# A change to a kernel

A Trainium2 kernel in Tile. Each change is traced through the code before it is run; then its result is given, and at the end why.

## The inputs

From the reference program:

~~~python
D_MODEL = 2048
BATCH = 1
SEQ = 512
DEPTH = 1
N_MIXERS = 4
Q_BLOCK = 128
EPS = 1e-6
FOX_HEADS = 16
FOX_HEAD_DIM = D_MODEL // FOX_HEADS
LRU_WIDTH = 2688
LRU_BLOCKS = 16
LRU_BLOCK_DIM = LRU_WIDTH // LRU_BLOCKS
CONV_WIDTH = 4
LRU_C = 8.0
SB_HEADS = 16
SB_HEAD_DIM = D_MODEL // SB_HEADS
MLSTM_HEADS = 4
MLSTM_QK_DIM = D_MODEL // 2 // MLSTM_HEADS
MLSTM_V_DIM = D_MODEL // MLSTM_HEADS
MLSTM_CHUNK = 64
MLSTM_M_INIT = -1e30
D_FF = 4 * D_MODEL
kernel_name = 'interleaved_fox_rglru_stickbreak_mlstm_trunk'
_drawn_inputs = setup_inputs
def setup_inputs(seed: int = 0) -> dict:
    key = jax.random.key(seed)
    ks = jax.random.split(key, 24)
    n0, n1, n2, n3 = _n_of(0), _n_of(1), _n_of(2), _n_of(3)
    D, W, NB, bd = D_MODEL, LRU_WIDTH, LRU_BLOCKS, LRU_BLOCK_DIM
    x = jax.random.normal(ks[0], (BATCH, SEQ, D), jnp.float32)
    norm_g = 1.0 + 0.02 * jax.random.normal(ks[1], (DEPTH, 4, D), jnp.float32)
    mlp_w1 = _dense(ks[2], (DEPTH, D, D_FF), D)
    mlp_w2 = _dense(ks[3], (DEPTH, D_FF, D), D_FF)
    fox_w_in = _dense(ks[4], (n0, D, 3 * D + FOX_HEADS), D)
    fox_b_f = 3.0 + 0.1 * jax.random.normal(ks[5], (n0, FOX_HEADS), jnp.float32)
    fox_w_out = _dense(ks[6], (n0, D, D), D)
    lru_w_in = _dense(ks[7], (n1, D, 2 * W), D)
    lru_conv_w = _dense(ks[8], (n1, CONV_WIDTH, W), CONV_WIDTH)
    lru_conv_b = 0.01 * jax.random.normal(ks[9], (n1, W), jnp.float32)
    lru_w_r = _dense(ks[10], (n1, NB, bd, bd), bd)
    lru_b_r = 0.01 * jax.random.normal(ks[11], (n1, W), jnp.float32)
    lru_w_i = _dense(ks[12], (n1, NB, bd, bd), bd)
    lru_b_i = 0.01 * jax.random.normal(ks[13], (n1, W), jnp.float32)
    a_c = jax.random.uniform(ks[14], (n1, W), jnp.float32, minval=0.9, maxval=0.999)
    p = a_c ** (1.0 / LRU_C)
    lru_lambda = jnp.log(p) - jnp.log1p(-p)
    lru_w_out = _dense(ks[15], (n1, W, D), W)
    sb_w_in = _dense(ks[16], (n2, D, 3 * D), D)
    sb_w_out = _dense(ks[17], (n2, D, D), D)
    mlstm_w_in = _dense(ks[18], (n3, D, 3 * D + 2 * MLSTM_HEADS), D)
    mlstm_b_if = jnp.stack([-1.0 + 0.1 * jax.random.normal(ks[19], (n3, MLSTM_HEADS), jnp.float32),
                            3.0 + 0.1 * jax.random.normal(ks[20], (n3, MLSTM_HEADS), jnp.float32)], axis=1)
    mlstm_head_g = 1.0 + 0.02 * jax.random.normal(ks[21], (n3, D), jnp.float32)
    mlstm_w_out = _dense(ks[22], (n3, D, D), D)
    return {'x': x, 'norm_g': norm_g, 'mlp_w1': mlp_w1, 'mlp_w2': mlp_w2,
            'fox_w_in': fox_w_in, 'fox_b_f': fox_b_f, 'fox_w_out': fox_w_out,
            'lru_w_in': lru_w_in, 'lru_conv_w': lru_conv_w, 'lru_conv_b': lru_conv_b,
            'lru_w_r': lru_w_r, 'lru_b_r': lru_b_r, 'lru_w_i': lru_w_i, 'lru_b_i': lru_b_i,
            'lru_lambda': lru_lambda, 'lru_w_out': lru_w_out,
            'sb_w_in': sb_w_in, 'sb_w_out': sb_w_out,
            'mlstm_w_in': mlstm_w_in, 'mlstm_b_if': mlstm_b_if, 'mlstm_head_g': mlstm_head_g,
            'mlstm_w_out': mlstm_w_out}
def setup_inputs(seed=0):
    import zlib
    import numpy as np
    out = dict(_drawn_inputs(seed))
    spreads = {}
    factors = {}
    for name, (base, spread) in spreads.items():
        noise = np.random.default_rng([zlib.crc32(name.encode()), seed]).standard_normal(out[name].shape)
        drawn = base * np.exp(spread * noise) if base else spread * noise
        out[name] = __import__('jax').numpy.asarray(drawn.astype(out[name].dtype))
    for name, factor in factors.items():
        out[name] = (out[name] * factor).astype(out[name].dtype)
    return out
~~~

## The kernel

This version passes the check below. Parts that the changes do not touch are left out, as marked.

~~~python
import math
from contextlib import ExitStack
import concourse.bass as bass
import concourse.tile as tile
from concourse import mybir
from concourse.masks import make_identity
from concourse._compat import with_exitstack
F32 = mybir.dt.float32
F32R = mybir.dt.float32r
AF = mybir.ActivationFunctionType
ALU = mybir.AluOpType
AX = mybir.AxisListType
P = 128
S = 512
D = 2048
H = 16
DFF = 8192
KT = D // P
FT = DFF // P
TT = S // P
NC = D // 512
NPLACE = KT + 2
SLOT = 7 * 256
NRING = 8
WBASE = NRING * 2 * SLOT
NCOL = WBASE + 4 * SLOT
ABASE = NPLACE * 1024
NPAIR = FT // 2
NSTR = NPAIR - 2
CHUNK = 6
WARM = 9
EPS = 1e-6
NEG = -3.0e38
@with_exitstack
def fox_layer(ctx, tc, xT, x, wq, wk, wv, wf, wo, w1p, w1s, w2s, w2p, gcol, grow, bf, out):
    nc = tc.nc
    cpool = ctx.enter_context(tc.tile_pool(name="cpool", bufs=1))
    wpool = ctx.enter_context(tc.tile_pool(name="wpool", bufs=3))
    ps_acc = ctx.enter_context(tc.tile_pool(name="ps_acc", bufs=4, space=bass.MemoryType.PSUM))
    ps_att = ctx.enter_context(tc.tile_pool(name="ps_att", bufs=4, space=bass.MemoryType.PSUM))
    dpool = ctx.enter_context(tc.tile_pool(name="dpool", bufs=1, space=bass.MemoryType.DRAM))
    opr = cpool.tile([P, NCOL], F32R, name="opr")
    def psum_acc(name):
        return ps_acc.tile([P, 512], F32, tag="acc", name=name)
    def psum_att(name):
        return ps_att.tile([P, 512], F32, tag="att", name=name)
    bank = [0]
    def psum(name):
        bank[0] += 1
        return psum_acc(name) if bank[0] % 8 in (1, 2, 3, 4) else psum_att(name)
    def f32(ap):
        return ap.bitcast(F32)
    def raw_tile(name):
        return wpool.tile([P, 2048], F32, tag="raw", name=name)
    wplace = [-1]
    def load_split(src, name, pieces=1, between=None):
        wplace[0] += 1
        at = WBASE + wplace[0] % 3 * 2048
        raw = raw_tile(f"raw_{name}")
        hi, lo = opr[:, at:at + 1024], opr[:, at + 1024:at + 2048]
        n = 1024 // pieces
        for i in range(pieces):
            c = slice(i * n, (i + 1) * n)
            if between:
                between(i)
            nc.sync.dma_start(raw[:, c], src[:, c])
            nc.scalar.copy(hi[:, c], raw[:, c])
            nc.vector.tensor_tensor(out=lo[:, c], in0=raw[:, c], in1=f32(hi[:, c]), op=ALU.subtract)
        return hi, lo
    def mm3(o, a, b, start, stop):
        nc.tensor.matmul(o, a[0], b[0], start=start, stop=False)
        nc.tensor.matmul(o, a[0], b[1], start=False, stop=False)
        nc.tensor.matmul(o, a[1], b[0], start=False, stop=stop)
    def act_pair():
        place[0] += 1
        i = place[0] % NPLACE * 1024
        return opr[:, i:i + 512], opr[:, i + 512:i + 1024]
    def att_op(at, n):
        return opr[:, ABASE + at:ABASE + at + n], opr[:, ABASE + at + n:ABASE + at + 2 * n]
    def part_mean(ssq, n, pool, name):
        s = pool.tile([P, n], F32, tag=f"pm_{n}", name=f"s_{name}", bufs=2)
        nc.vector.tensor_reduce(s, ssq, axis=AX.X, op=ALU.add)
        nc.vector.tensor_scalar(out=s, in0=s, scalar1=0.25 / D, scalar2=0.25 * EPS, op0=ALU.mult, op1=ALU.add)
        return s
    def rsqrt_mean(r, last, part, pool, n, name):
        v = pool.tile([P, n], F32, tag=f"rs_v{n}", name=f"v_{name}", bufs=2)
        y = pool.tile([P, n], F32, tag=f"rs_y{n}", name=f"y_{name}", bufs=2)
        nc.vector.scalar_tensor_tensor(out=v, in0=last, scalar=0.25 / D, in1=part, op0=ALU.mult, op1=ALU.add)
        if n == 1:
            nc.scalar.activation(y, last, AF.Sqrt, bias=part, scale=0.25 / D)
        else:
            nc.scalar.activation(y, v, AF.Sqrt)
        nc.vector.reciprocal(r, y)
        nc.vector.tensor_tensor(out=v, in0=v, in1=r, op=ALU.mult)
        nc.vector.tensor_tensor(out=v, in0=v, in1=y, op=ALU.add)
        nc.vector.reciprocal(r, v)
    def to_row(col, pool, name):
        ps = psum_att(f"row_{name}")
        for t in range(TT):
            dg = pool.tile([P, P], F32, tag="dg", name=f"dg_{name}_{t}", bufs=2)
# ... lines 101 to 103 left out
    ones = cpool.tile([P, P], F32, name="ones")
    nc.vector.memset(ones, 1.0)
    gc = cpool.tile([P, 2, KT], F32, name="gc")
    nc.scalar.dma_start(gc, gcol)
    bft = cpool.tile([H, 1], F32, name="bft")
    nc.gpsimd.dma_start(bft, bf)
    ident = cpool.tile([P, P], F32, name="ident")
    make_identity(nc, ident)
    place = [-1]
    def load_sqrt():
        t = cpool.tile([P, 1], F32, tag="sqt", name="sqt")
        nc.scalar.activation(t, ones[:, 0:1], AF.Sqrt)
# ... lines 116 to 119 left out
    r0col = cpool.tile([P, TT], F32, name="r0col")
    ccol = cpool.tile([P, TT, H], F32, name="ccol")
    cumd = dpool.tile([H, S], F32, name="cumd")
    od = dpool.tile([H, P, S], F32, name="od")
    with ExitStack() as att:
        vp = att.enter_context(tc.tile_pool(name="vp", bufs=1))
        rrow = vp.tile([P, S], F32, name="rrow")
        rq = vp.tile([P, S], F32, name="rq")
        cum = vp.tile([H, S], F32, name="cum")
        xg = []
        def v_units(g, before=None):
# ... lines 131 to 144 left out
            def evac():
# ... lines 146 to 152 left out
                v32 = vp.tile([P, 512], F32, tag="v32", name=f"v32_{g}")
# ... lines 154 to 156 left out
        with ExitStack() as st:
            sp = st.enter_context(tc.tile_pool(name="sp", bufs=2))
            sacc = sp.tile([P, S], F32, tag="sacc", name="sacc", bufs=1)
            wft = sp.tile([P, KT, H], F32, tag="wft", name="wft", bufs=1)
            wfs = sp.tile([P, KT, 48], F32R, tag="wfs", name="wfs", bufs=1)
            def prep_x(k):
                xr = sp.tile([P, S], F32, tag="xr", name=f"xr_{k}", bufs=4)
# ... lines 164 to 176 left out
                else:
                    sq = sp.tile([P, S], F32, tag="sq", name=f"sq_{k}")
# ... lines 179 to 186 left out
            eps4 = sp.tile([P, TT], F32, tag="eps4", name="eps4", bufs=1)
# ... lines 188 to 197 left out
            def small(name):
                return sp.tile([H, S], F32, tag="sm", name=name, bufs=4)
# ... lines 200 to 217 left out
        ap_ = att.enter_context(tc.tile_pool(name="ap_", bufs=1))
        def proj(h):
            res = {}
            def unit(which, hb):
                def go():
# ... lines 223 to 231 left out
                    if hb == 1:
                        t = ap_.tile([P, S], F32, tag=which + "32", name=f"{which}32_{h}")
# ... lines 234 to 241 left out
        def attention(h, res, vs, v32):
            hl = h % 4
            lg, pts = [], []
            def scores():
                cb = ap_.tile([P, S], F32, tag="cb", name=f"cb_{h}", bufs=2)
                nc.sync.dma_start(cb, cumd[h, :].partition_broadcast(P))
                nm = ap_.tile([P, TT], F32, tag="nm", name=f"nm_{h}", bufs=2)
                den = ap_.tile([P, TT], F32, tag="den", name=f"den_{h}", bufs=2)
                for i in range(TT):
# ... lines 251 to 256 left out
                    L = ap_.tile([P, n], F32, tag=f"L{i}", name=f"L_{h}_{i}")
# ... lines 258 to 263 left out
                rd = ap_.tile([P, TT], F32, tag="rd", name=f"rd_{h}", bufs=2)
# ... lines 265 to 267 left out
            def turn():
                for j in range(TT):
                    n = S - j * P
                    ps = psum_att(f"t_{h}_{j}")
                    for i in range(j, TT):
                        nc.tensor.transpose(ps[:, (i - j) * P:(i - j + 1) * P], lg[i][:, j * P:(j + 1) * P], ident)
                    if j == TT - 1:
                        t = ap_.tile([P, P], F32, tag="pt3", name=f"pt3_{h}")
                        nc.scalar.copy(t, ps[:, :n])
                        pts.append(t)
                    else:
                        th, tl = att_op(6144 + (0, 1024, 1792)[j], n)
                        nc.scalar.copy(th, ps[:, :n])
                        nc.vector.tensor_tensor(out=tl, in0=ps[:, :n], in1=f32(th), op=ALU.subtract)
                        pts.append((th, tl))
            def values():
                ps = psum_att(f"o_{h}")
                c = slice(hl * P, (hl + 1) * P)
                for j in range(TT - 1):
                    mm3(ps[:, j * P:], [vv[:, c] for vv in vs[j]], pts[j], j == 0, False)
                nc.tensor.matmul(ps[:, (TT - 1) * P:], v32[:, c], pts[TT - 1], start=False, stop=True)
                o = ap_.tile([P, S], F32, tag="o32", name=f"o32_{h}", bufs=4)
                nc.scalar.copy(o, ps)
                nc.sync.dma_start(od[h], o)
# ... lines 292 to 322 left out
        def split_o(h):
            o = ap_.tile([P, S], F32, tag="o32", name=f"o_{h}", bufs=4)
# ... lines 325 to 330 left out
        def out_unit(py, c, kb, ts=range(TT)):
# ... lines 332 to 348 left out
    AOF = [1, 6, 0, 4, 3, 5, 2]
    def t8_combine(z):
        nc.vector.tensor_tensor(out=z[:, 4:6], in0=z[:, 1:3], in1=z[:, 0:1].to_broadcast([P, 2, 256]), op=ALU.add)
        nc.vector.scalar_tensor_tensor(out=z[:, 6], in0=z[:, 4], scalar=-1.0, in1=z[:, 2], op0=ALU.mult, op1=ALU.subtract)
        nc.vector.tensor_tensor(out=z[:, 7], in0=z[:, 3], in1=z[:, 6], op=ALU.subtract)
    def split7(z, at):
        hi, lo = slots(at, 7), slots(at + SLOT, 7)
        nc.scalar.copy(hi, z[:, 1:8])
        nc.vector.tensor_tensor(out=lo, in0=z[:, 1:8], in1=f32(hi), op=ALU.subtract)
        return hi, lo
    def slots(at, n):
        return opr[:, at:at + n * 256].rearrange("p (n c) -> p n c", c=256)
    tplace = [0]
    def load_seven(src, name):
        raw = raw_tile(f"raw_{name}").rearrange("p (n c) -> p n c", c=256)
        nc.sync.dma_start(raw[:, 0:4], src)
        t8_combine(raw)
        tplace[0] += 1
        return split7(raw, WBASE + tplace[0] % 2 * 2 * SLOT)
    def mm3b(o, a, b, start, stop):
        nc.tensor.matmul(o, a[0], b[0], start=start, stop=False, skip_group_check=True)
        nc.tensor.matmul(o, a[0], b[1], start=False, stop=False, skip_group_check=True)
        nc.tensor.matmul(o, a[1], b[0], start=False, stop=stop, skip_group_check=True)
    RA = 8 * 10 * 256
    def xop(p, i):
        if i < 2:
            at, step = RA + p * 1024 + i * 256, 512
        else:
            at, step = p * 2560 + (i - 2) * 256, 1280
        return opr[:, at:at + 256], opr[:, at + step:at + step + 256]
    ssq = cpool.tile([P, TT, NC], F32, name="ssq")
    ssx = cpool.tile([P, TT, NC], F32, name="ssx")
    r1 = cpool.tile([P, TT], F32, name="r1")
    r2 = cpool.tile([P, TT], F32, name="r2")
    x2d = dpool.tile([P, TT, D], F32, name="x2d")
    hd = dpool.tile([NPAIR, P, 1024], F32, name="hd")
    md = dpool.tile([4, P, 7, 512], F32, name="md")
    halves = [range(0, TT // 2), range(TT // 2, TT)]
    ph = []
    with ExitStack() as trs:
        tr = trs.enter_context(tc.tile_pool(name="tr", bufs=1, reuse_waits="tile"))
        ybig = {}
        for t in (2, 3, 0, 1):
            for cc in range(2):
                ybig[t, cc] = tr.tile([P, 1024], F32, tag=f"yg{t}", name=f"yg_{t}_{cc}", bufs=2)
        yg = {(t, c): ybig[t, c // 2][:, c % 2 * 512:(c % 2 + 1) * 512] for t in range(TT) for c in range(NC)}
        g1 = {}
        def load_g1(c):
            g1[c] = tr.tile([P, 512], F32, tag="g1", name=f"g1_{c}", bufs=2)
            nc.gpsimd.dma_start(g1[c], grow[0, c * 512:(c + 1) * 512].partition_broadcast(P))
        def evac_y(py, c, ts):
            for t in ts:
                nc.vector.tensor_tensor(out=yg[t, c], in0=py[t], in1=g1[c], op=ALU.mult)
                nc.scalar.activation(py[t], py[t], AF.Square, accum_out=ssq[:, t, c:c + 1])
        def norm1(hf):
            ts = slice(2 * hf, 2 * hf + 2)
            rsqrt_mean(r1[:, ts], ssq[:, ts, NC - 1], part1[:, ts], cpool, 2, f"r1_{hf}")
        def residual(hf, c, on_pool):
            for t in halves[hf]:
                xx = tr.tile([P, 512], F32, tag="xt", name=f"xt_{c}_{t}", bufs=2)
                cs = slice(c * 512, (c + 1) * 512)
                nc.gpsimd.dma_start(xx, x[t * P:(t + 1) * P, cs])
                y, r = yg[t, c], r1[:, t:t + 1]
                if on_pool:
                    nc.gpsimd.tensor_scalar(out=y, in0=y, scalar1=r, scalar2=None, op0=ALU.mult)
                    nc.gpsimd.tensor_tensor(out=y, in0=y, in1=xx, op=ALU.add)
                else:
                    nc.vector.scalar_tensor_tensor(out=y, in0=y, scalar=r, in1=xx, op0=ALU.mult, op1=ALU.add)
                nc.sync.dma_start(x2d[:, t, cs], y)
                nc.scalar.activation(xx, y, AF.Square, accum_out=ssx[:, t, c:c + 1])
        def norm2(hf):
            ts = slice(2 * hf, 2 * hf + 2)
            part = part_mean(ssx[:, ts, 0:NC - 1], 2, cpool, f"r2_{hf}")
            rsqrt_mean(r2[:, ts], ssx[:, ts, NC - 1], part, cpool, 2, f"r2_{hf}")
            for c in (0, 2, 1, 3):
                for t in halves[hf]:
                    nc.scalar.activation(yg[t, c], yg[t, c], AF.Copy, scale=r2[:, t:t + 1])
        def turn(hf, p):
            ps = psum_att(f"xT_{hf}_{p}")
            for i, k in enumerate((p + 8, p)):
                for n, t in enumerate(halves[hf]):
                    nc.tensor.transpose(ps[:, 256 * i + n * P:256 * i + (n + 1) * P], yg[t, k // 4][:, k % 4 * P:(k % 4 + 1) * P], ident)
            if hf == 0:
                for i, k in enumerate((p + 8, p)):
                    hi, lo = xop(p, i)
                    g = gc[:, 1, k:k + 1]
                    src = ps[:, 256 * i:256 * (i + 1)]
                    nc.scalar.activation(hi, src, AF.Copy, scale=g)
                    nc.vector.scalar_tensor_tensor(out=lo, in0=src, scalar=g, in1=f32(hi), op0=ALU.mult, op1=ALU.subtract)
                return None
            x4 = tr.tile([P, 1024], F32, tag="yg0", name=f"x4_{p}", bufs=2)
            for i, k in enumerate((p + 8, p)):
                nc.scalar.activation(x4[:, 512 + 256 * i:768 + 256 * i], ps[:, 256 * i:256 * (i + 1)], AF.Copy, scale=gc[:, 1, k:k + 1])
            at = p * 2560
            nc.scalar.copy(opr[:, at:at + 512], x4[:, 512:1024])
            nc.vector.tensor_tensor(out=opr[:, at + 1280:at + 1792], in0=x4[:, 512:1024], in1=f32(opr[:, at:at + 512]), op=ALU.subtract)
            return x4
        def mix(p, x4):
            at = RA + p * 1024
            z = x4.rearrange("p (n c) -> p n c", c=256)
            nc.vector.tensor_tensor(out=x4[:, 0:512], in0=f32(opr[:, at:at + 512]), in1=f32(opr[:, at + 512:at + 1024]), op=ALU.add)
            m4 = tr.tile([P, 1024], F32, tag="yg1", name=f"m4_{p}", bufs=2)
            m = m4.rearrange("p (n c) -> p n c", c=256)
            nc.vector.tensor_tensor(out=m[:, 0:2], in0=z[:, 1:3], in1=z[:, 3:4].to_broadcast([P, 2, 256]), op=ALU.subtract)
            nc.vector.tensor_tensor(out=m[:, 2], in0=m[:, 1], in1=z[:, 1], op=ALU.add)
            nc.vector.tensor_tensor(out=m[:, 3], in0=z[:, 0], in1=m[:, 2], op=ALU.subtract)
            return m4
        def split_mix(p, m4):
            hi, lo = opr[:, p * 2560 + 256:p * 2560 + 1280], opr[:, p * 2560 + 1536:p * 2560 + 2560]
            nc.scalar.copy(hi, m4)
            nc.vector.tensor_tensor(out=lo, in0=m4, in1=f32(hi), op=ALU.subtract)
        load_g1(0)
        evac_y(py0, 0, range(TT))
        for c in range(1, NC - 1):
# ... lines 463 to 466 left out
            evac_y(py, c, range(TT))
        part1 = part_mean(ssq[:, :, 0:NC - 1], TT, cpool, "r1")
        load_g1(NC - 1)
        py = [psum_acc(f"py_{NC - 1}_{t}") for t in range(TT)]
        for hf in range(2):
            for kb in range(8):
                out_unit(py, NC - 1, kb, halves[hf])
                if hf == 1:
                    if kb == 0:
                        norm1(0)
                        for c in range(NC):
                            residual(0, c, c % 2 == 1)
                        norm2(0)
                    if kb >= 6:
                        for p in range(4 * kb - 24, 4 * kb - 20):
                            turn(0, p)
            evac_y(py, NC - 1, halves[hf])
        ph = [psum_acc(f"ph_{f}") for f in range(4)]
        def plain(hf, p):
            w = load_split(w1p[p], f"a{hf}_{p}")
            cols = slice(256 * hf, 256 * (hf + 1))
# ... lines 488 to 496 left out
        for p in range(8):
            plain(0, p)
            if p == 0:
                norm1(1)
                for c in range(NC):
                    residual(1, c, c == 1)
                norm2(1)
        x4, m4 = {}, {}
        for p in range(3):
            x4[p] = turn(1, p)
            if p < 2:
                m4[p] = mix(p, x4[p])
        for p in range(8):
            plain(1, p)
            split_mix(p, m4[p])
            if p + 2 < 8:
                m4[p + 2] = mix(p + 2, x4[p + 2])
            if p + 3 < 8:
                x4[p + 3] = turn(1, p + 3)
    with ExitStack() as w1s_:
        w1pool = w1s_.enter_context(tc.tile_pool(name="w1pool", bufs=2, reuse_waits="tile"))
        def square(h4, src, n):
            if src is not None:
                nc.scalar.activation(h4, src, AF.Relu)
            nc.scalar.activation(h4, h4, AF.Square)
            nc.gpsimd.dma_start(hd[n], h4)
        for n in range(2):
            h4 = w1pool.tile([P, 1024], F32, tag="h4", name=f"h4_{n}")
            for fh in range(2):
                for hf, i in enumerate(((2, 0), (1, 3))[fh]):
                    nc.scalar.activation(h4[:, i * 256:(i + 1) * 256], ph[2 * n + fh][:, hf * 256:(hf + 1) * 256], AF.Relu)
            square(h4, None, n)
        WHERE = [(0, 0), (3, 1), (1, 1), (0, 1), (2, 0), (1, 0), (3, 0)]
        FIRST = {0: 0, 1: 2, 2: 4, 3: 1}
        def evac_seven(b, n):
            ev = w1pool.tile([P, 7, 256], F32, tag="ev", name=f"ev_{n}")
            s1 = w1pool.tile([P, 1, 256], F32, tag="s1", name=f"s1_{n}")
            h4 = w1pool.tile([P, 1024], F32, tag="h4", name=f"h4_{n}")
            two = [z.rearrange("p (n c) -> p n c", c=256) for z in b]
            nc.scalar.copy(s1[:, 0], b[0][:, 0:256])
            nc.vector.tensor_tensor(out=ev[:, 0:6:5], in0=two[1], in1=s1.to_broadcast([P, 2, 256]), op=ALU.add)
            nc.vector.tensor_tensor(out=ev[:, 1], in0=b[2][:, 0:256], in1=ev[:, 0], op=ALU.add)
            nc.vector.scalar_tensor_tensor(out=ev[:, 2:7:4], in0=two[0][:, 1:2].to_broadcast([P, 2, 256]), scalar=-1.0, in1=ev[:, 0:2],
                                           op0=ALU.mult, op1=ALU.subtract)
            nc.vector.tensor_tensor(out=ev[:, 3:5], in0=two[3], in1=ev[:, 1:3], op=ALU.add)
            square(h4, ev[:, 3:7].rearrange("p n c -> p (n c)"), n)
        for n in range(2, NPAIR):
            b = [(psum_acc if n % 2 else psum_att)(f"ps_{n}_{i}") for i in range(4)]
            for g in range(4):
                w = load_seven(w1s[n - 2, g], f"a{n}_{g}")
                for j in range(7):
                    bi, part = WHERE[j]
                    for kk in range(2):
                        p = 2 * g + kk
                        mm3b(b[bi][:, part * 256:(part + 1) * 256], [zz[:, j, kk * P:(kk + 1) * P] for zz in w], xop(p, AOF[j]),
                             p == 0 and FIRST[bi] == j, p == 7)
            evac_seven(b, n)
    def load_h(pool, n):
        h8 = pool.tile([P, 8, 256], F32, tag="h8", name=f"h8_{n}", bufs=2)
        nc.gpsimd.dma_start(h8[:, 0:4], hd[n].rearrange("p (n c) -> p n c", c=256))
        nc.vector.tensor_tensor(out=h8[:, 4:6], in0=h8[:, 2:4], in1=h8[:, 0:1].to_broadcast([P, 2, 256]), op=ALU.subtract)
        nc.vector.tensor_tensor(out=h8[:, 6], in0=h8[:, 5], in1=h8[:, 2], op=ALU.add)
        nc.vector.tensor_tensor(out=h8[:, 7], in0=h8[:, 1], in1=h8[:, 6], op=ALU.subtract)
        return split7(h8, n % NRING * 2 * SLOT)
    NCHUNK = NSTR // CHUNK
    hops = {}
    bank[0] = 4
    wlast, hlast = {}, {}
    def last_w(i):
        raw = raw_tile(f"raw_z{i}")
        nc.sync.dma_start(raw[:, 0:1024], w2p[i // 2, i % 2])
        hi, lo = opr[:, i * 2048:i * 2048 + 1024], opr[:, i * 2048 + 1024:i * 2048 + 2048]
        nc.scalar.copy(hi, raw[:, 0:1024])
        nc.vector.tensor_tensor(out=lo, in0=raw[:, 0:1024], in1=f32(hi), op=ALU.subtract)
        for kk in range(2):
            wlast[i // 2, 2 * (i % 2) + kk] = [z[:, kk * 512:(kk + 1) * 512] for z in (hi, lo)]
    with ExitStack() as w2s_:
        w2pool = w2s_.enter_context(tc.tile_pool(name="w2pool", bufs=2, reuse_waits="tile"))
        def last_h(i):
            n = NSTR + i
            raw = w2pool.tile([P, 2048], F32, tag="h8", name=f"hz_{i}", bufs=2)
            nc.gpsimd.dma_start(raw[:, 0:1024], hd[n])
            at = 6 * 2 * SLOT + i * 2048
            hi, lo = opr[:, at:at + 1024], opr[:, at + 1024:at + 2048]
            nc.scalar.copy(hi, raw[:, 0:1024])
            nc.vector.tensor_tensor(out=lo, in0=raw[:, 0:1024], in1=f32(hi), op=ALU.subtract)
            for fh in range(2):
                for hf, m in enumerate(((2, 0), (1, 3))[fh]):
                    hlast[2 * i + fh, hf] = [z[:, m * 256:(m + 1) * 256] for z in (hi, lo)]
        def want(n):
            if n < NSTR:
                hops[n] = load_h(w2pool, n)
        for n in range(3):
            want(n)
        for ci in range(NCHUNK):
            n0 = ci * CHUNK
            for cp in range(4):
                po = []
                for k in range(CHUNK):
                    n = n0 + k
                    w = load_seven(w2s[n, cp], f"b{n}_{cp}")
                    for j in range(7):
                        if k == 0:
                            po.append(psum(f"po_{ci}_{cp}_{j}"))
                        for t in range(2):
                            mm3b(po[j][:, t * 256:(t + 1) * 256], [zz[:, AOF[j], t * P:(t + 1) * P] for zz in hops[n]], [zz[:, j] for zz in w],
                                 k == 0 and t == 0, k == CHUNK - 1)
                    if ci == 0 and cp == 0 and k < 3:
                        want(n + 3)
                    elif ci > 0 and cp == 0 and k in (0, 2):
                        want(n0 + 4 + k // 2)
                    if cp in (1, 2) and k == 2:
                        want(n0 + CHUNK + cp - 1)
                    if cp == 3 and k in (2, 4):
                        want(n0 + CHUNK + 1 + k // 2)
                    if ci == NCHUNK - 1:
                        if cp in (1, 2) and k == 2:
                            last_h(cp - 1)
                        if cp == 3 and k > 0:
                            for i in range((k - 1) * 8 // 5, k * 8 // 5):
                                last_w(i)
                for j in range(7):
                    st = w2pool.tile([P, 512], F32, tag="st", name=f"st_{ci}_{cp}_{j}", bufs=4)
                    nc.scalar.copy(st, po[j])
                    if ci == 0:
                        nc.gpsimd.dma_start(md[cp, :, j], st)
                    else:
                        nc.gpsimd.dma_start(md[cp, :, j], st, accum_op=ALU.add)
    with ExitStack() as es_:
        ep = es_.enter_context(tc.tile_pool(name="ep", bufs=1, reuse_waits="tile"))
        acc = [ep.tile([P, TT, 2, 256], F32, tag=f"acc{cp}", name=f"acc{cp}") for cp in range(4)]
        g3b = ep.tile([P, 2, 4, 256], F32, tag="g3", name="g3b")
        nc.gpsimd.dma_start(g3b.rearrange("p a b c -> p (a b c)"), grow[1, :].partition_broadcast(P))
        def gather(cp):
            ma = raw_tile(f"ma_{cp}").rearrange("p (n c) -> p n c", c=512)
            mb = raw_tile(f"mb_{cp}").rearrange("p (n c) -> p n c", c=512)
            nc.sync.dma_start(ma, md[cp, :, 0:4])
            nc.sync.dma_start(mb[:, 0:3], md[cp, :, 4:7])
            p1, p3, p2, p5 = [ma[:, i] for i in range(4)]
            p7, p6, p4 = [mb[:, i] for i in range(3)]
            def two(z):
                return z.rearrange("p (t c) -> p t c", c=256)
            def y(hf, ch):
                return acc[cp][:, 2 * hf:2 * hf + 2, ch]
            nc.vector.tensor_tensor(out=p6, in0=p1, in1=p6, op=ALU.add)
            nc.vector.tensor_tensor(out=y(0, 0), in0=two(p1), in1=two(p2), op=ALU.add)
            nc.vector.tensor_tensor(out=p3, in0=p3, in1=p5, op=ALU.subtract)
            nc.vector.tensor_tensor(out=y(0, 1), in0=two(p3), in1=two(p6), op=ALU.subtract)
            nc.vector.tensor_tensor(out=p7, in0=p6, in1=p7, op=ALU.add)
            nc.vector.tensor_tensor(out=y(1, 0), in0=two(p7), in1=two(p4), op=ALU.add)
            nc.vector.scalar_tensor_tensor(out=y(1, 1), in0=two(p5), scalar=-1.0, in1=two(p7), op0=ALU.mult, op1=ALU.subtract)
        for cp in range(4):
            gather(cp)
        r3 = cpool.tile([P, TT], F32, name="r3")
        ssq3 = cpool.tile([P, TT, 5], F32, name="ssq3")
        x2 = {}
        def reload(t):
            x2[t] = raw_tile(f"x2_{t}")
            nc.sync.dma_start(x2[t], x2d[:, t])
        for t in range(TT - 1):
            reload(t)
        for t in range(TT):
            pieces = [(cp, 0, 2) for cp in range(4)] if t < TT - 1 else [(cp, 0, 2) for cp in range(3)] + [(3, 0, 1), (3, 1, 2)]
            n = len(pieces)
            ys = []
# ... lines 662 to 681 left out
            x4 = x2[t].rearrange("p (a b c) -> p a b c", a=2, b=4)
            for cp, c0, c1 in reversed(pieces):
                y = acc[cp][:, t, c0:c1]
                nc.vector.scalar_tensor_tensor(out=y, in0=y, scalar=r, in1=x4[:, c0:c1, cp], op0=ALU.mult, op1=ALU.add)
                nc.sync.dma_start(o4[:, c0:c1, cp], y)
            if t == 0:
                reload(TT - 1)
def kernel(**inputs):
    import numpy as np
    import concourse.bacc as bacc
    from concourse.bass_utils import run_bass_kernel_spmd
    a = {n: np.asarray(v) for n, v in inputs.items()}
    x = a["x"][0]
    w_in = a["fox_w_in"][0]
    def by_column(w):
        n = w.shape[1] // P
        return w.reshape(KT, P, n, P).transpose(2, 1, 0, 3).reshape(n, P, KT * P)
    def by_row(w, n):
        return w.reshape(n, 2, P, NC, 512).transpose(3, 0, 2, 1, 4).reshape(NC, n, P, 1024)
    def by_sevens(w):
        return w.reshape(w.shape[:3] + (4, 256))[:, :, :, [1, 0, 3, 2]]
    g = a["norm_g"][0]
    w1, w2 = a["mlp_w1"][0], a["mlp_w2"][0]
    arrays = {
        "xT": x.reshape(S, KT, P).transpose(2, 1, 0),
        "x": x,
        "wq": by_column(w_in[:, :D]),
        "wk": by_column(w_in[:, D:2 * D]),
        "wv": by_row(w_in[:, 2 * D:3 * D], KT // 2),
        "wf": w_in[:, 3 * D:].reshape(KT, P, H).transpose(1, 0, 2),
        "wo": by_row(a["fox_w_out"][0], KT // 2),
        "w1p": w1[:, :512].reshape(2, 8, P, 512).transpose(1, 2, 0, 3).reshape(8, P, 1024),
        "w1s": by_sevens(w1.reshape(2, 4, 2, P, NPAIR, 2, P).transpose(4, 1, 3, 0, 5, 2, 6)[2:]),
        "w2s": by_sevens(w2.reshape(NPAIR, 2, P, 2, 4, 256).transpose(0, 4, 2, 1, 3, 5)[:NSTR]),
        "w2p": w2[NSTR * 256:].reshape(2, 2, P, 2, 4, 256).transpose(4, 0, 2, 1, 3, 5).reshape(4, 2, P, 1024),
        "gcol": np.stack([g[0], g[2]]).reshape(2, KT, P).transpose(2, 0, 1),
        "grow": np.stack([g[1], g[3]]),
        "bf": a["fox_b_f"][0].reshape(H, 1),
    }
    arrays = {n: np.ascontiguousarray(v) for n, v in arrays.items()}
    nc = bacc.Bacc("TRN2", target_bir_lowering=False, num_devices=1)
    aps = {n: nc.dram_tensor(f"in_{n}", v.shape, mybir.dt.from_np(v.dtype), kind="ExternalInput").ap() for n, v in arrays.items()}
    out = nc.dram_tensor("out_y", (S, D), F32, kind="ExternalOutput").ap()
    with tile.TileContext(nc) as tc:
        fox_layer(tc, *aps.values(), out)
    r = run_bass_kernel_spmd(nc, [{f"in_{n}": v for n, v in arrays.items()}], core_ids=[0])
    return r.results[0]["out_y"].reshape(1, S, D)
~~~

## The check

Each version is built for the chip and then run in the instruction-level simulator with its race detector on. The run must end, and the outputs must be finite and agree with the reference within bounds. A version can fail by a data race, a semaphore race, a deadlock, NaN or inf, wrong values, a read of memory that it has not written, or a refusal by the build. The simulator fills memory that was never written with NaN and refuses most reads of bytes that still belong to an earlier tile. Tile gives a tile its slot at its first write; tiles of one tag take their slots in the order in which the code first writes them, while other ready work may be reordered; a deadlock over slots is found when the kernel is built.

## Change 1, to the kernel above

~~~diff
--- before.py
+++ after.py
@@ -35,7 +35,8 @@
 def fox_layer(ctx, tc, xT, x, wq, wk, wv, wf, wo, w1p, w1s, w2s, w2p, gcol, grow, bf, out):
     nc = tc.nc
     cpool = ctx.enter_context(tc.tile_pool(name="cpool", bufs=1))
-    wpool = ctx.enter_context(tc.tile_pool(name="wpool", bufs=3))
+    first = ctx.enter_context(ExitStack())
+    wpool = first.enter_context(tc.tile_pool(name="wpool", bufs=3, reuse_waits="tile"))
     ps_acc = ctx.enter_context(tc.tile_pool(name="ps_acc", bufs=4, space=bass.MemoryType.PSUM))
     ps_att = ctx.enter_context(tc.tile_pool(name="ps_att", bufs=4, space=bass.MemoryType.PSUM))
     dpool = ctx.enter_context(tc.tile_pool(name="dpool", bufs=1, space=bass.MemoryType.DRAM))
@@ -51,7 +52,7 @@
     def f32(ap):
         return ap.bitcast(F32)
     def raw_tile(name):
-        return wpool.tile([P, 2048], F32, tag="raw", name=name)
+        return wpool.tile([P, 1024], F32, tag="raw", name=name)
     wplace = [-1]
     def load_split(src, name, pieces=1, between=None):
         wplace[0] += 1
@@ -347,22 +348,21 @@
                 pending[2]()
                 load_sqrt()
     AOF = [1, 6, 0, 4, 3, 5, 2]
-    def t8_combine(z):
-        nc.vector.tensor_tensor(out=z[:, 4:6], in0=z[:, 1:3], in1=z[:, 0:1].to_broadcast([P, 2, 256]), op=ALU.add)
-        nc.vector.scalar_tensor_tensor(out=z[:, 6], in0=z[:, 4], scalar=-1.0, in1=z[:, 2], op0=ALU.mult, op1=ALU.subtract)
-        nc.vector.tensor_tensor(out=z[:, 7], in0=z[:, 3], in1=z[:, 6], op=ALU.subtract)
+    def slots(at, n):
+        return opr[:, at:at + n * 256].rearrange("p (n c) -> p n c", c=256)
     def split7(z, at):
         hi, lo = slots(at, 7), slots(at + SLOT, 7)
-        nc.scalar.copy(hi, z[:, 1:8])
-        nc.vector.tensor_tensor(out=lo, in0=z[:, 1:8], in1=f32(hi), op=ALU.subtract)
+        nc.scalar.copy(hi, z)
+        nc.vector.tensor_tensor(out=lo, in0=z, in1=f32(hi), op=ALU.subtract)
         return hi, lo
-    def slots(at, n):
-        return opr[:, at:at + n * 256].rearrange("p (n c) -> p n c", c=256)
     tplace = [0]
     def load_seven(src, name):
-        raw = raw_tile(f"raw_{name}").rearrange("p (n c) -> p n c", c=256)
-        nc.sync.dma_start(raw[:, 0:4], src)
-        t8_combine(raw)
+        raw = spool.tile([P, 7, 256], F32, tag="seven", name=f"seven_{name}")
+        nc.sync.dma_start(raw[:, 3:5], src[:, 1:3])
+        nc.sync.dma_start(raw[:, 0:3], src[:, 1:4])
+        nc.gpsimd.dma_start(raw[:, 3:5], src[:, 0:1].to_broadcast([P, 2, 256]), accum_op=ALU.add)
+        nc.vector.tensor_tensor(out=raw[:, 5], in0=raw[:, 3], in1=raw[:, 1], op=ALU.add)
+        nc.vector.tensor_tensor(out=raw[:, 6], in0=raw[:, 2], in1=raw[:, 5], op=ALU.add)
         tplace[0] += 1
         return split7(raw, WBASE + tplace[0] % 2 * 2 * SLOT)
     def mm3b(o, a, b, start, stop):
@@ -392,9 +392,14 @@
             for cc in range(2):
                 ybig[t, cc] = tr.tile([P, 1024], F32, tag=f"yg{t}", name=f"yg_{t}_{cc}", bufs=2)
         yg = {(t, c): ybig[t, c // 2][:, c % 2 * 512:(c % 2 + 1) * 512] for t in range(TT) for c in range(NC)}
-        g1 = {}
+        g1, xt, dg = {}, {}, {}
+        def load_x(hf):
+            for c in range(NC):
+                for t in halves[hf]:
+                    xt[t, c] = tr.tile([P, 512], F32, tag="xt", name=f"xt_{c}_{t}", bufs=8)
+                    nc.gpsimd.dma_start(xt[t, c], x[t * P:(t + 1) * P, c * 512:(c + 1) * 512])
         def load_g1(c):
-            g1[c] = tr.tile([P, 512], F32, tag="g1", name=f"g1_{c}", bufs=2)
+            g1[c] = tr.tile([P, 512], F32, tag="g1", name=f"g1_{c}")
             nc.gpsimd.dma_start(g1[c], grow[0, c * 512:(c + 1) * 512].partition_broadcast(P))
         def evac_y(py, c, ts):
             for t in ts:
@@ -403,31 +408,25 @@
         def norm1(hf):
             ts = slice(2 * hf, 2 * hf + 2)
             rsqrt_mean(r1[:, ts], ssq[:, ts, NC - 1], part1[:, ts], cpool, 2, f"r1_{hf}")
-        def residual(hf, c, on_pool):
+        def residual(hf, c):
             for t in halves[hf]:
-                xx = tr.tile([P, 512], F32, tag="xt", name=f"xt_{c}_{t}", bufs=2)
-                cs = slice(c * 512, (c + 1) * 512)
-                nc.gpsimd.dma_start(xx, x[t * P:(t + 1) * P, cs])
-                y, r = yg[t, c], r1[:, t:t + 1]
-                if on_pool:
-                    nc.gpsimd.tensor_scalar(out=y, in0=y, scalar1=r, scalar2=None, op0=ALU.mult)
-                    nc.gpsimd.tensor_tensor(out=y, in0=y, in1=xx, op=ALU.add)
-                else:
-                    nc.vector.scalar_tensor_tensor(out=y, in0=y, scalar=r, in1=xx, op0=ALU.mult, op1=ALU.add)
-                nc.sync.dma_start(x2d[:, t, cs], y)
+                y, r, xx = yg[t, c], r1[:, t:t + 1], xt[t, c]
+                nc.vector.scalar_tensor_tensor(out=y, in0=y, scalar=r, in1=xx, op0=ALU.mult, op1=ALU.add)
                 nc.scalar.activation(xx, y, AF.Square, accum_out=ssx[:, t, c:c + 1])
+                nc.sync.dma_start(x2d[:, t, c * 512:(c + 1) * 512], y)
         def norm2(hf):
             ts = slice(2 * hf, 2 * hf + 2)
             part = part_mean(ssx[:, ts, 0:NC - 1], 2, cpool, f"r2_{hf}")
             rsqrt_mean(r2[:, ts], ssx[:, ts, NC - 1], part, cpool, 2, f"r2_{hf}")
-            for c in (0, 2, 1, 3):
-                for t in halves[hf]:
-                    nc.scalar.activation(yg[t, c], yg[t, c], AF.Copy, scale=r2[:, t:t + 1])
+            for t in halves[hf]:
+                dg[t] = tr.tile([P, P], F32, tag="dg", name=f"dg_{t}", bufs=4)
+                nc.vector.tensor_scalar(out=dg[t], in0=ident, scalar1=r2[:, t:t + 1], scalar2=None, op0=ALU.mult)
         def turn(hf, p):
             ps = psum_att(f"xT_{hf}_{p}")
             for i, k in enumerate((p + 8, p)):
                 for n, t in enumerate(halves[hf]):
-                    nc.tensor.transpose(ps[:, 256 * i + n * P:256 * i + (n + 1) * P], yg[t, k // 4][:, k % 4 * P:(k % 4 + 1) * P], ident)
+                    nc.tensor.matmul(ps[:, 256 * i + n * P:256 * i + (n + 1) * P], yg[t, k // 4][:, k % 4 * P:(k % 4 + 1) * P], dg[t],
+                                     start=True, stop=True)
             if hf == 0:
                 for i, k in enumerate((p + 8, p)):
                     hi, lo = xop(p, i)
@@ -450,8 +449,8 @@
             m4 = tr.tile([P, 1024], F32, tag="yg1", name=f"m4_{p}", bufs=2)
             m = m4.rearrange("p (n c) -> p n c", c=256)
             nc.vector.tensor_tensor(out=m[:, 0:2], in0=z[:, 1:3], in1=z[:, 3:4].to_broadcast([P, 2, 256]), op=ALU.subtract)
-            nc.vector.tensor_tensor(out=m[:, 2], in0=m[:, 1], in1=z[:, 1], op=ALU.add)
-            nc.vector.tensor_tensor(out=m[:, 3], in0=z[:, 0], in1=m[:, 2], op=ALU.subtract)
+            nc.vector.scalar_tensor_tensor(out=m[:, 2], in0=m[:, 1], scalar=-1.0, in1=z[:, 1], op0=ALU.mult, op1=ALU.subtract)
+            nc.vector.tensor_tensor(out=m[:, 3], in0=z[:, 0], in1=m[:, 2], op=ALU.add)
             return m4
         def split_mix(p, m4):
             hi, lo = opr[:, p * 2560 + 256:p * 2560 + 1280], opr[:, p * 2560 + 1536:p * 2560 + 2560]
@@ -467,6 +466,7 @@
             evac_y(py, c, range(TT))
         part1 = part_mean(ssq[:, :, 0:NC - 1], TT, cpool, "r1")
         load_g1(NC - 1)
+        load_x(0)
         py = [psum_acc(f"py_{NC - 1}_{t}") for t in range(TT)]
         for hf in range(2):
             for kb in range(8):
@@ -475,8 +475,9 @@
                     if kb == 0:
                         norm1(0)
                         for c in range(NC):
-                            residual(0, c, c % 2 == 1)
+                            residual(0, c)
                         norm2(0)
+                        load_x(1)
                     if kb >= 6:
                         for p in range(4 * kb - 24, 4 * kb - 20):
                             turn(0, p)
@@ -499,7 +500,7 @@
             if p == 0:
                 norm1(1)
                 for c in range(NC):
-                    residual(1, c, c == 1)
+                    residual(1, c)
                 norm2(1)
         x4, m4 = {}, {}
         for p in range(3):
@@ -513,25 +514,38 @@
                 m4[p + 2] = mix(p + 2, x4[p + 2])
             if p + 3 < 8:
                 x4[p + 3] = turn(1, p + 3)
+    first.close()
+    second = ctx.enter_context(ExitStack())
+    spool = second.enter_context(tc.tile_pool(name="spool", bufs=4, reuse_waits="tile"))
+    hs_ = ctx.enter_context(ExitStack())
+    hpool = hs_.enter_context(tc.tile_pool(name="hpool", bufs=2, reuse_waits="tile", side="right"))
+    hops = {}
+    def want(n):
+        if n >= NSTR:
+            return
+        h8 = hpool.tile([P, 8, 256], F32, tag="h8", name=f"h8_{n}")
+        nc.gpsimd.dma_start(h8[:, 0:4], hd[n].rearrange("p (n c) -> p n c", c=256))
+        nc.vector.tensor_tensor(out=h8[:, 4:6], in0=h8[:, 2:4], in1=h8[:, 0:1].to_broadcast([P, 2, 256]), op=ALU.subtract)
+        nc.vector.scalar_tensor_tensor(out=h8[:, 6], in0=h8[:, 5], scalar=-1.0, in1=h8[:, 2], op0=ALU.mult, op1=ALU.subtract)
+        nc.vector.tensor_tensor(out=h8[:, 7], in0=h8[:, 1], in1=h8[:, 6], op=ALU.add)
+        hops[n] = split7(h8[:, 1:8], n % NRING * 2 * SLOT)
     with ExitStack() as w1s_:
         w1pool = w1s_.enter_context(tc.tile_pool(name="w1pool", bufs=2, reuse_waits="tile"))
-        def square(h4, src, n):
-            if src is not None:
-                nc.scalar.activation(h4, src, AF.Relu)
+        def square(h4, n):
             nc.scalar.activation(h4, h4, AF.Square)
             nc.gpsimd.dma_start(hd[n], h4)
         for n in range(2):
-            h4 = w1pool.tile([P, 1024], F32, tag="h4", name=f"h4_{n}")
+            h4 = w1pool.tile([P, 7, 256], F32, tag="ev", name=f"h4_{n}").rearrange("p n c -> p (n c)")[:, 0:1024]
             for fh in range(2):
                 for hf, i in enumerate(((2, 0), (1, 3))[fh]):
                     nc.scalar.activation(h4[:, i * 256:(i + 1) * 256], ph[2 * n + fh][:, hf * 256:(hf + 1) * 256], AF.Relu)
-            square(h4, None, n)
+            square(h4, n)
         WHERE = [(0, 0), (3, 1), (1, 1), (0, 1), (2, 0), (1, 0), (3, 0)]
         FIRST = {0: 0, 1: 2, 2: 4, 3: 1}
         def evac_seven(b, n):
             ev = w1pool.tile([P, 7, 256], F32, tag="ev", name=f"ev_{n}")
             s1 = w1pool.tile([P, 1, 256], F32, tag="s1", name=f"s1_{n}")
-            h4 = w1pool.tile([P, 1024], F32, tag="h4", name=f"h4_{n}")
+            h4 = ev[:, 3:7].rearrange("p n c -> p (n c)")
             two = [z.rearrange("p (n c) -> p n c", c=256) for z in b]
             nc.scalar.copy(s1[:, 0], b[0][:, 0:256])
             nc.vector.tensor_tensor(out=ev[:, 0:6:5], in0=two[1], in1=s1.to_broadcast([P, 2, 256]), op=ALU.add)
@@ -539,7 +553,8 @@
             nc.vector.scalar_tensor_tensor(out=ev[:, 2:7:4], in0=two[0][:, 1:2].to_broadcast([P, 2, 256]), scalar=-1.0, in1=ev[:, 0:2],
                                            op0=ALU.mult, op1=ALU.subtract)
             nc.vector.tensor_tensor(out=ev[:, 3:5], in0=two[3], in1=ev[:, 1:3], op=ALU.add)
-            square(h4, ev[:, 3:7].rearrange("p n c -> p (n c)"), n)
+            nc.scalar.activation(h4, h4, AF.Relu)
+            square(h4, n)
         for n in range(2, NPAIR):
             b = [(psum_acc if n % 2 else psum_att)(f"ps_{n}_{i}") for i in range(4)]
             for g in range(4):
@@ -550,44 +565,49 @@
                         p = 2 * g + kk
                         mm3b(b[bi][:, part * 256:(part + 1) * 256], [zz[:, j, kk * P:(kk + 1) * P] for zz in w], xop(p, AOF[j]),
                              p == 0 and FIRST[bi] == j, p == 7)
+                if n == NPAIR - 1 and g > 0:
+                    want(g - 1)
             evac_seven(b, n)
-    def load_h(pool, n):
-        h8 = pool.tile([P, 8, 256], F32, tag="h8", name=f"h8_{n}", bufs=2)
-        nc.gpsimd.dma_start(h8[:, 0:4], hd[n].rearrange("p (n c) -> p n c", c=256))
-        nc.vector.tensor_tensor(out=h8[:, 4:6], in0=h8[:, 2:4], in1=h8[:, 0:1].to_broadcast([P, 2, 256]), op=ALU.subtract)
-        nc.vector.tensor_tensor(out=h8[:, 6], in0=h8[:, 5], in1=h8[:, 2], op=ALU.add)
-        nc.vector.tensor_tensor(out=h8[:, 7], in0=h8[:, 1], in1=h8[:, 6], op=ALU.subtract)
-        return split7(h8, n % NRING * 2 * SLOT)
     NCHUNK = NSTR // CHUNK
-    hops = {}
     bank[0] = 4
     wlast, hlast = {}, {}
     def last_w(i):
-        raw = raw_tile(f"raw_z{i}")
-        nc.sync.dma_start(raw[:, 0:1024], w2p[i // 2, i % 2])
+        raw = spool.tile([P, 7, 256], F32, tag="seven", name=f"raw_z{i}").rearrange("p n c -> p (n c)")[:, 0:1024]
+        nc.sync.dma_start(raw, w2p[i // 2, i % 2])
         hi, lo = opr[:, i * 2048:i * 2048 + 1024], opr[:, i * 2048 + 1024:i * 2048 + 2048]
-        nc.scalar.copy(hi, raw[:, 0:1024])
-        nc.vector.tensor_tensor(out=lo, in0=raw[:, 0:1024], in1=f32(hi), op=ALU.subtract)
+        nc.scalar.copy(hi, raw)
+        nc.vector.tensor_tensor(out=lo, in0=raw, in1=f32(hi), op=ALU.subtract)
         for kk in range(2):
             wlast[i // 2, 2 * (i % 2) + kk] = [z[:, kk * 512:(kk + 1) * 512] for z in (hi, lo)]
+    def last_h(i):
+        n = NSTR + i
+        raw = hpool.tile([P, 8, 256], F32, tag="h8", name=f"hz_{i}").rearrange("p n c -> p (n c)")[:, 0:1024]
+        nc.gpsimd.dma_start(raw, hd[n])
+        at = 6 * 2 * SLOT + i * 2048
+        hi, lo = opr[:, at:at + 1024], opr[:, at + 1024:at + 2048]
+        nc.scalar.copy(hi, raw)
+        nc.vector.tensor_tensor(out=lo, in0=raw, in1=f32(hi), op=ALU.subtract)
+        for fh in range(2):
+            for hf, m in enumerate(((2, 0), (1, 3))[fh]):
+                hlast[2 * i + fh, hf] = [z[:, m * 256:(m + 1) * 256] for z in (hi, lo)]
+    acc = {}
+    def gather(cp, pool, staged):
+        acc[cp] = pool.tile([P, TT, 2, 256], F32, tag=f"acc{cp}", name=f"acc{cp}")
+        for t in range(2):
+            m = staged(f"m_{cp}_{t}")
+            nc.sync.dma_start(m, md[cp, :, :, t * 256:(t + 1) * 256])
+            p1, p3, p2, p5, p7, p6, p4 = [m[:, i] for i in range(7)]
+            y = [[acc[cp][:, 2 * hf + t, ch] for ch in range(2)] for hf in range(2)]
+            nc.vector.tensor_tensor(out=p6, in0=p1, in1=p6, op=ALU.add)
+            nc.vector.tensor_tensor(out=y[0][0], in0=p1, in1=p2, op=ALU.add)
+            nc.vector.tensor_tensor(out=p3, in0=p3, in1=p5, op=ALU.subtract)
+            nc.vector.tensor_tensor(out=y[0][1], in0=p3, in1=p6, op=ALU.subtract)
+            nc.vector.tensor_tensor(out=p7, in0=p6, in1=p7, op=ALU.add)
+            nc.vector.tensor_tensor(out=y[1][0], in0=p7, in1=p4, op=ALU.add)
+            nc.vector.scalar_tensor_tensor(out=y[1][1], in0=p5, scalar=-1.0, in1=p7, op0=ALU.mult, op1=ALU.subtract)
+    ep = None
     with ExitStack() as w2s_:
-        w2pool = w2s_.enter_context(tc.tile_pool(name="w2pool", bufs=2, reuse_waits="tile"))
-        def last_h(i):
-            n = NSTR + i
-            raw = w2pool.tile([P, 2048], F32, tag="h8", name=f"hz_{i}", bufs=2)
-            nc.gpsimd.dma_start(raw[:, 0:1024], hd[n])
-            at = 6 * 2 * SLOT + i * 2048
-            hi, lo = opr[:, at:at + 1024], opr[:, at + 1024:at + 2048]
-            nc.scalar.copy(hi, raw[:, 0:1024])
-            nc.vector.tensor_tensor(out=lo, in0=raw[:, 0:1024], in1=f32(hi), op=ALU.subtract)
-            for fh in range(2):
-                for hf, m in enumerate(((2, 0), (1, 3))[fh]):
-                    hlast[2 * i + fh, hf] = [z[:, m * 256:(m + 1) * 256] for z in (hi, lo)]
-        def want(n):
-            if n < NSTR:
-                hops[n] = load_h(w2pool, n)
-        for n in range(3):
-            want(n)
+        w2pool = w2s_.enter_context(tc.tile_pool(name="w2pool", bufs=6, reuse_waits="tile"))
         for ci in range(NCHUNK):
             n0 = ci * CHUNK
             for cp in range(4):
@@ -602,7 +622,7 @@
                             mm3b(po[j][:, t * 256:(t + 1) * 256], [zz[:, AOF[j], t * P:(t + 1) * P] for zz in hops[n]], [zz[:, j] for zz in w],
                                  k == 0 and t == 0, k == CHUNK - 1)
                     if ci == 0 and cp == 0 and k < 3:
-                        want(n + 3)
+                        want(k + 3)
                     elif ci > 0 and cp == 0 and k in (0, 2):
                         want(n0 + 4 + k // 2)
                     if cp in (1, 2) and k == 2:
@@ -610,48 +630,36 @@
                     if cp == 3 and k in (2, 4):
                         want(n0 + CHUNK + 1 + k // 2)
                     if ci == NCHUNK - 1:
-                        if cp in (1, 2) and k == 2:
-                            last_h(cp - 1)
+                        if cp == 0 and k in (4, 5):
+                            last_h(k - 4)
+                            if k == 5:
+                                hs_.close()
+                                ep = ctx.enter_context(tc.tile_pool(name="ep", bufs=1, reuse_waits="tile", side="right"))
+                        if cp > 0 and k == 3:
+                            gather(cp - 1, ep, lambda name: spool.tile([P, 7, 256], F32, tag="seven", name=name))
                         if cp == 3 and k > 0:
                             for i in range((k - 1) * 8 // 5, k * 8 // 5):
                                 last_w(i)
                 for j in range(7):
-                    st = w2pool.tile([P, 512], F32, tag="st", name=f"st_{ci}_{cp}_{j}", bufs=4)
+                    st = w2pool.tile([P, 512], F32, tag="st", name=f"st_{ci}_{cp}_{j}")
                     nc.scalar.copy(st, po[j])
                     if ci == 0:
                         nc.gpsimd.dma_start(md[cp, :, j], st)
                     else:
                         nc.gpsimd.dma_start(md[cp, :, j], st, accum_op=ALU.add)
+    second.close()
     with ExitStack() as es_:
-        ep = es_.enter_context(tc.tile_pool(name="ep", bufs=1, reuse_waits="tile"))
-        acc = [ep.tile([P, TT, 2, 256], F32, tag=f"acc{cp}", name=f"acc{cp}") for cp in range(4)]
-        g3b = ep.tile([P, 2, 4, 256], F32, tag="g3", name="g3b")
+        ep3 = es_.enter_context(tc.tile_pool(name="ep3", bufs=1, reuse_waits="tile"))
+        g3b = ep3.tile([P, 2, 4, 256], F32, tag="g3", name="g3b")
         nc.gpsimd.dma_start(g3b.rearrange("p a b c -> p (a b c)"), grow[1, :].partition_broadcast(P))
-        def gather(cp):
-            ma = raw_tile(f"ma_{cp}").rearrange("p (n c) -> p n c", c=512)
-            mb = raw_tile(f"mb_{cp}").rearrange("p (n c) -> p n c", c=512)
-            nc.sync.dma_start(ma, md[cp, :, 0:4])
-            nc.sync.dma_start(mb[:, 0:3], md[cp, :, 4:7])
-            p1, p3, p2, p5 = [ma[:, i] for i in range(4)]
-            p7, p6, p4 = [mb[:, i] for i in range(3)]
-            def two(z):
-                return z.rearrange("p (t c) -> p t c", c=256)
-            def y(hf, ch):
-                return acc[cp][:, 2 * hf:2 * hf + 2, ch]
-            nc.vector.tensor_tensor(out=p6, in0=p1, in1=p6, op=ALU.add)
-            nc.vector.tensor_tensor(out=y(0, 0), in0=two(p1), in1=two(p2), op=ALU.add)
-            nc.vector.tensor_tensor(out=p3, in0=p3, in1=p5, op=ALU.subtract)
-            nc.vector.tensor_tensor(out=y(0, 1), in0=two(p3), in1=two(p6), op=ALU.subtract)
-            nc.vector.tensor_tensor(out=p7, in0=p6, in1=p7, op=ALU.add)
-            nc.vector.tensor_tensor(out=y(1, 0), in0=two(p7), in1=two(p4), op=ALU.add)
-            nc.vector.scalar_tensor_tensor(out=y(1, 1), in0=two(p5), scalar=-1.0, in1=two(p7), op0=ALU.mult, op1=ALU.subtract)
-        for cp in range(4):
-            gather(cp)
+        def big(name):
+            return ep3.tile([P, 8, 256], F32, tag="big", name=name, bufs=3)
+        gather(3, ep3, lambda name: big(name)[:, 0:7])
         r3 = cpool.tile([P, TT], F32, name="r3")
         ssq3 = cpool.tile([P, TT, 5], F32, name="ssq3")
         x2 = {}
         def reload(t):
-            x2[t] = raw_tile(f"x2_{t}")
+            x2[t] = big(f"x2_{t}").rearrange("p n c -> p (n c)")
             nc.sync.dma_start(x2[t], x2d[:, t])
         for t in range(TT - 1):
             reload(t)
~~~

### Trace

1. The hunks in order.
   - `wpool` moves to an ExitStack `first`, with `raw` tiles of 1024 columns.
   - `load_seven` uses `spool` (tag `seven`), two sync DMAs and a gpsimd accumulating DMA; `split7` takes seven slots directly.
   - `xt` gets 8 buffers and `load_x`; `g1` gets one buffer.
   - `residual` loses its gpsimd form; `norm2` builds `dg`; `turn` multiplies by `dg`.
   - `mix` changes the sign of `m[:, 2]`.
   - New pools: `spool`, and `hpool` on the right. `want` moves into the last w1 pass.
   - `h4` lives in `ev`. `last_h` moves to cp 0. `gather` runs per 256 columns, three of them inside the last chunk, into `ep`; the tail uses `ep3`.

2. Are the seven weight terms the same? The old list z1..z7 had z4=z1+z0, z5=z2+z0, z6=-z4-z2, z7=z3-z6. The new raw[0:3] is z1,z2,z3, and raw[3:5] is z1,z2 plus z0 twice. raw[5]=z4+z2 is -z6; raw[6]=z3+z4+z2 is z7. Only term 5 changes sign, so its partner must change too.

3. In w1 the partner is `xop(p, AOF[5])`, i=5, at p*2560+768. `split_mix` writes m0..m3 from p*2560+256, so i=5 is m2. It was m1+z1 and is now -m1-z1, while m3=z0+m2 keeps its value. In w2 the partner is index 5 of `h8[:, 1:8]`, which is h6, now -h5-h2, with h7=h1+h6 unchanged. Both products are preserved.

4. Can the accumulate meet unfinished data? The sync DMA `raw[:, 3:5], src[:, 1:3]` writes exactly the bytes that the gpsimd DMA reads and writes. The Trainium skill's DMA page says an accumulating DMA must wait for the earlier DMA's semaphore. These are overlapping accesses of one tile, so Tile records the dependency and places that wait; the vector read of raw[3] depends on the accumulate likewise. The same page allows accumulation from GpSimd and a repeated source. The destination names each element once.

5. Who owns the `opr` bytes when `want(0..2)` runs at n=31? want(0) follows group g=1 and writes columns 0..3583, the home of p=0 and p=1 (0..5119), already read. want(1) follows g=2 and writes 3584..7167, p=1,2. want(2) follows g=3 and writes 7168..10751, p=2..4. Each write comes after those reads in the code, so a WAR dependency holds it. hd[0..2] were written at n=0..2.

6. The ring later: at ci=0, cp=3, k=2, want(8) takes slot 0, whose last reader was k=0. At ci=4, last_h(0) and last_h(1) write 21504..25599, slots 6 and 7, which held n=22 and 23 from chunk 3. last_w at k=1 writes 0..2047, slot 0, read for the last time at k=0; at k=5 it reaches 16383, in slots 3 and 4, read for the last time at k=3 and k=4.

7. Does any call use `hpool` after `hs_.close()` at ci=4, cp=0, k=5? The remaining calls are want(30) and above, which return at `if n >= NSTR`. The right side then holds `ep`. On the left the order is spool, w1pool closed, w2pool closed, `second.close()`, ep3; each closing is last-in first-out. `first.close()` comes after `trs` has closed.

8. Space, in bytes beside `opr` (143360) and `cpool`. Old tr phase: 24576+32768+4096+4096=65536. New: 12288+32768+2048+16384+2048=65536. The w1 phase has 28672+16384+14336+2048=61440. The last w2 chunk has 28672+12288+24576=65536. The tail has 24576+8192+8192+24576=65536, equal to the old tail of 40960+24576. A scratch tag from `ep` in the hidden tail would add the same amount it added before. The peaks equal the total that was built before.

9. `turn`: with lhsT a yg block [s, d] and rhs diag(r2), the result is yg[s, d]*r2[s] transposed, which the in-place scaling plus transpose gave. Four single-matmul groups share a bank, each with start and stop on its own 128 columns. The skill's PSUM page says a start clears bits and not data, and no later matmul accumulates there. All operands are F32 in SBUF with 128 partitions. `dg` has four buffers for four t.

10. Could tags starve? `xt`: load_x(0) fills 8; load_x(1) refills each after residual(0)'s Square, its last access, and it stands after that code. `g1` with one buffer: g1[c] is read only by evac_y(…, c). Lines 463 to 466 are left out; the printed evac of column 0 precedes the loop and load_g1(3) follows it, so the printed uses do not overlap. `yg0` and `yg1` are released by the hf=0 matmuls and the x2d DMAs, before x4 and m4.

11. `seven` with four buffers: `gather(cp-1)` at k=3 waits for the md accumulates of cp-1, whose po banks and st tiles come from earlier code, so no wait points forward. `big` with three: m_3_0, m_3_1, x2_0, x2_1, x2_2, x2_3; x2_1 waits for m_3_0, and x2_3 for x2_0, read at t=0 before `reload(TT - 1)`.

12. `gather`: md columns t*256 hold token block t, and the destination is `acc[cp][:, 2 * hf + t, ch]`, the same mapping as the old `two`. Slices 0..6 keep the order p1,p3,p2,p5,p7,p6,p4. In `evac_seven`, ev[3:7] is written by 5, 6, 3 and 4 before the in-place Relu and Square, and hd is written afterwards. For n<2, h4 fills all four blocks.

13. Narrower `raw`: `load_split` touches only 1024 columns, and no printed caller uses `raw_tile` after `first.close()`. Lines in `proj`, `v_units` and the tail are left out and are not judged.

14. No fault emerges. The riskiest new access is the accumulate onto raw[3:5], closed by Tile's dependency on `nc.sync.dma_start(raw[:, 3:5], src[:, 1:3])`. Next is the early ring write, closed by its place after the reads of those columns. The forecast is that it passes, with tight space and hidden lines as the remaining risk.

Verdict before the run: it passes the check (chance of passing: 85 in 100).

### Result

The version passed the check. It also gave the right result on a Trainium2 chip.

## Why change 1 passed

A near version was refused by the build:

~~~text
ValueError: only gpsimd can initiate dmas that cast (dtypes that differ, or float32r to float32r), but attempted to cast in_=AP(tensor=Tile(name='x2d_4950', shape=VecI64([128, 4, 2048]), dtype=dt.float32r, base_partition=0, manual_sbuf_range=None, manual_base_name=None, donated_from=None), offset=0, ap=[[8192, 128], [1, 2048]], const_val=None, runtime_checks=(), dep_tracking_offset=None) to out=AP(tensor=Tile(name='opr_69', shape=VecI64([128, 35840]), dtype=dt.float32r, base_partition=0, manual_sbuf_range=None, manual_base_name=None, donated_from=None), offset=28672, ap=[[35840, 128], [1, 2048]], const_val=None, runtime_checks=(), dep_tracking_offset=None)
[cut]
~~~

From that version to this one (the hunks that bear on the fault; 3 others are left out):

~~~diff
--- before.py
+++ after.py
@@ -516,5 +516,6 @@
                 x4[p + 3] = turn(1, p + 3)
     first.close()
-    spool = ctx.enter_context(tc.tile_pool(name="spool", bufs=4, reuse_waits="tile"))
+    second = ctx.enter_context(ExitStack())
+    spool = second.enter_context(tc.tile_pool(name="spool", bufs=4, reuse_waits="tile"))
     hs_ = ctx.enter_context(ExitStack())
     hpool = hs_.enter_context(tc.tile_pool(name="hpool", bufs=2, reuse_waits="tile", side="right"))
@@ -647,16 +648,20 @@
                     else:
                         nc.gpsimd.dma_start(md[cp, :, j], st, accum_op=ALU.add)
+    second.close()
     with ExitStack() as es_:
         ep3 = es_.enter_context(tc.tile_pool(name="ep3", bufs=1, reuse_waits="tile"))
-        g3at, x2at = 6 * 2 * SLOT + 4096, [WBASE, WBASE + 2048, WBASE + 4096, 5 * 2 * SLOT]
-        nc.gpsimd.dma_start(opr[:, g3at:g3at + D], grow[1, :].bitcast(F32R).partition_broadcast(P))
-        g3b = f32(opr[:, g3at:g3at + D]).rearrange("p (a b c) -> p a b c", a=2, b=4)
-        gather(3, ep3)
+        g3b = ep3.tile([P, 2, 4, 256], F32, tag="g3", name="g3b")
+        nc.gpsimd.dma_start(g3b.rearrange("p a b c -> p (a b c)"), grow[1, :].partition_broadcast(P))
+        def big(name):
+            return ep3.tile([P, 8, 256], F32, tag="big", name=name, bufs=3)
+        gather(3, ep3, lambda name: big(name)[:, 0:7])
         r3 = cpool.tile([P, TT], F32, name="r3")
         ssq3 = cpool.tile([P, TT, 5], F32, name="ssq3")
         x2 = {}
-        for t in range(TT):
-            x2[t] = opr[:, x2at[t]:x2at[t] + D]
-            nc.sync.dma_start(x2[t], x2d[:, t].bitcast(F32R))
+        def reload(t):
+            x2[t] = big(f"x2_{t}").rearrange("p n c -> p (n c)")
+            nc.sync.dma_start(x2[t], x2d[:, t])
+        for t in range(TT - 1):
+            reload(t)
         for t in range(TT):
             pieces = [(cp, 0, 2) for cp in range(4)] if t < TT - 1 else [(cp, 0, 2) for cp in range(3)] + [(3, 0, 1), (3, 1, 2)]
@@ -683,9 +688,11 @@
             rsqrt_mean(r, ssq3[:, t, n - 1:n], part3, cpool, 1, f"r3_{t}")
             o4 = out[t * P:(t + 1) * P, :].rearrange("p (a b c) -> p a b c", a=2, b=4)
-            x4 = f32(x2[t]).rearrange("p (a b c) -> p a b c", a=2, b=4)
+            x4 = x2[t].rearrange("p (a b c) -> p a b c", a=2, b=4)
             for cp, c0, c1 in reversed(pieces):
                 y = acc[cp][:, t, c0:c1]
                 nc.vector.scalar_tensor_tensor(out=y, in0=y, scalar=r, in1=x4[:, c0:c1, cp], op0=ALU.mult, op1=ALU.add)
                 nc.sync.dma_start(o4[:, c0:c1, cp], y)
+            if t == 0:
+                reload(TT - 1)
 def kernel(**inputs):
     import numpy as np
~~~

The easiest place to break was the tail, where `x2[t]`, `g3b` and the staging for `gather(3, ...)` need room. The near version put `x2[t]` in `opr`, which is F32R, through `nc.sync.dma_start(x2[t], x2d[:, t].bitcast(F32R))`. The message names that pair, float32r `x2d` into `opr` at offset=28672 (`WBASE`, so t = 0), and gives the rule: only gpsimd may start a DMA that casts, float32r to float32r included. The Trainium skill's DMA page agrees: a float32r source is read as float32, so a float32r destination always casts.

Here `x2[t] = big(f"x2_{t}").rearrange("p n c -> p (n c)")` is an F32 tile and `nc.sync.dma_start(x2[t], x2d[:, t])` copies F32 to F32, so no cast arises. The near version's `grow` DMA into `opr` was also F32R but was issued from gpsimd, which that rule allows.

The tail's room comes from the end of `w2s_`, which frees `w2pool`'s 12288 bytes, and from `second.close()`, which frees `spool`'s 28672 bytes; together they make the 40960 bytes of `ep3`. The tail then takes 24576 + 8192 + 8192 + 24576 = 65536 bytes beside `opr` and `cpool`, as before the change.

The trace in hindsight. The forecast was right. Steps 8 and 11 decided the tail: recounted, 65536 bytes, and `big` gives `x2_1` the slot of `m_3_0` and `x2_3` that of `x2_0`. The trace never checked the dtypes of the tail's DMAs, the rule the near version broke; F32 on both sides of `reload` closes it. Step 10 rested on left-out lines for `g1` with one buffer, and step 8 on the unseen tail for scratch tiles; the pass settles both for this build. The chip run gave the right result, which bears out the sign pairing of steps 2 and 3 and the accumulate order of step 4.

To carry over. When a change moves a DMA's destination into a float32r tile, check the issuing engine: the build refuses it from sync when the destination is accessed as float32r, even with a float32r source, because it counts as a cast and only gpsimd may start one.
